# A change to a kernel

A Trainium2 kernel in raw Bass. Each change is traced through the code before it is run; then its result is given, and at the end why.

## The inputs

From the reference program:

~~~python
D_MODEL = 1024
BATCH = 1
SEQ = 256
DEPTH = 2
GRID_W = 64
CTX_LEN = 256
RMS_EPS = 1e-6
N_MOD = 9
D_FF = 2816
POOL_WINDOWS = (2, 4, 8, 16)
POOL_GROUPS = len(POOL_WINDOWS)
POOL_DIM = D_MODEL // 2
POOL_GROUP_DIM = POOL_DIM // POOL_GROUPS
MLA_HEADS = D_MODEL // 128
QK_NOPE_DIM = 64
QK_ROPE_DIM = 32
QK_HEAD_DIM = QK_NOPE_DIM + QK_ROPE_DIM
V_HEAD_DIM = 64
Q_LORA_RANK = 768
KV_LORA_RANK = 256
ROPE_AXIS_DIM = QK_ROPE_DIM // 2
ROPE_THETA = 10000.0
ATTN_SCALE = 1.0 / math.sqrt(QK_HEAD_DIM)
QBLOCK = 128
AB_IN_DIM = POOL_DIM + Q_LORA_RANK + KV_LORA_RANK + QK_ROPE_DIM
AB_OUT_DIM = POOL_DIM + MLA_HEADS * V_HEAD_DIM
CONV_DIM = D_MODEL
CONV_WIDTH = 3
N_EVEN = (DEPTH + 1) // 2
N_ODD = DEPTH // 2
kernel_name = 'hybrid_pool_mla_shortconv_dit_block'
_drawn_inputs = setup_inputs
def setup_inputs(seed: int = 0) -> dict:
    key = jax.random.key(seed)
    ks = jax.random.split(key, 24)
    def nrm(k, shape, scale):
        return jax.random.normal(k, shape, jnp.float32) * scale
    D, F = D_MODEL, D_FF
    return {
        'x': nrm(ks[0], (BATCH, SEQ, D), 1.0),
        'c': nrm(ks[1], (BATCH, D), 1.0),
        'ctx': nrm(ks[2], (BATCH, CTX_LEN, D), 1.0),
        'c_ctx': nrm(ks[3], (D,), 1.0),
        'norm_g': 1.0 + nrm(ks[4], (DEPTH, 3, D), 0.02),
        'w_mod': nrm(ks[5], (DEPTH, D, N_MOD * D), 0.5 * D ** -0.5),
        'b_mod': nrm(ks[6], (DEPTH, N_MOD * D), 0.02),
        'ffn_w_gate': nrm(ks[7], (DEPTH, 2, D, F), D ** -0.5),
        'ffn_w_up': nrm(ks[8], (DEPTH, 2, D, F), D ** -0.5),
        'ffn_w_down': nrm(ks[9], (DEPTH, 2, F, D), F ** -0.5),
        'ab_w_in': nrm(ks[10], (N_EVEN, D, AB_IN_DIM), D ** -0.5),
        'pool_w': nrm(ks[11], (N_EVEN, POOL_GROUPS, POOL_GROUP_DIM, POOL_GROUP_DIM), POOL_GROUP_DIM ** -0.5),
        'pool_scale': 1.0 + nrm(ks[12], (N_EVEN, POOL_DIM), 0.1),
        'q_norm_g': 1.0 + nrm(ks[13], (N_EVEN, Q_LORA_RANK), 0.02),
        'w_uq': nrm(ks[14], (N_EVEN, Q_LORA_RANK, MLA_HEADS * QK_HEAD_DIM), Q_LORA_RANK ** -0.5),
        'kv_norm_g': 1.0 + nrm(ks[15], (N_EVEN, KV_LORA_RANK), 0.02),
        'w_ukv': nrm(ks[16], (N_EVEN, KV_LORA_RANK, MLA_HEADS * (QK_NOPE_DIM + V_HEAD_DIM)), KV_LORA_RANK ** -0.5),
        'ab_w_out': nrm(ks[17], (N_EVEN, AB_OUT_DIM, D), AB_OUT_DIM ** -0.5),
        'conv_w_in': nrm(ks[18], (N_ODD, D, 3 * CONV_DIM), D ** -0.5),
        'conv_w': nrm(ks[19], (N_ODD, CONV_WIDTH, CONV_DIM), CONV_WIDTH ** -0.5),
        'conv_w_out': nrm(ks[20], (N_ODD, CONV_DIM, D), CONV_DIM ** -0.5),
        'final_norm_g': 1.0 + nrm(ks[21], (D,), 0.02),
    }
def setup_inputs(seed=0):
    import zlib
    import numpy as np
    out = dict(_drawn_inputs(seed))
    spreads = {}
    factors = {'ctx': 4.654,
     'norm_g': 3.898,
     'q_norm_g': 8.0,
     'w_uq': 2.669,
     'kv_norm_g': 8.0,
     'final_norm_g': 2.765}
    for name, (base, spread) in spreads.items():
        noise = np.random.default_rng([zlib.crc32(name.encode()), seed]).standard_normal(out[name].shape)
        drawn = base * np.exp(spread * noise) if base else spread * noise
        out[name] = __import__('jax').numpy.asarray(drawn.astype(out[name].dtype))
    for name, factor in factors.items():
        out[name] = (out[name] * factor).astype(out[name].dtype)
    return out
~~~

## The kernel

This version passes the check below. Parts that the changes do not touch are left out, as marked.

~~~python
import numpy as np
import concourse.bass as bass
from concourse import mybir
from contextlib import ExitStack
D, T, FF = 1024, 256, 2816
P = 128
KT = D // P
STEPS = FF // (2 * P)
BLOCK = 3
CH = 2048
RING = 3
MIX_CHUNKS, CONV_CHUNKS = 16, 16
HEADS, NOPE, ROPE, VD = 8, 64, 32, 64
QR, KVR = 768 // P, 256 // P
PAIRS = HEADS // 2
EPS = 1e-6
ATTN_SCALE = 1.0 / float(np.sqrt(NOPE + ROPE))
WINDOWS = (2, 4, 8, 16)
PAD = 8
PW = T + 2 * PAD
LAYERS, NMOD = 2, 9
HALVES = 2 * NMOD
HALF = 512
PARAM = {}
_at = 0
for _name, _n in (("norm_g", LAYERS * 3 * KT), ("b_mod", LAYERS * NMOD * KT), ("pool_scale", 4), ("q_norm_g", QR),
                  ("kv_norm_g", KVR), ("conv_w", 3 * KT), ("final_norm_g", KT), ("cond", 2 * KT)):
    PARAM[_name] = _at
    _at += _n
N_PARAM = _at
PASS = [0, 49, 82, 131]
MIX, CONV = 33, 115
N_CHUNKS = 164
START_HALVES = 4
MOD = {0: (4, 1, (0, 1, 2, 3, 4)), 1: (20, 2, (1, 4)), 2: (28, 2, (1, 4)), 3: (36, 0, ())}
BOTH = MOD[1][0]
TAKEN = {0: 1, "mix": 33, 1: 41, 2: 73, "conv": 105, 3: 113}
def mod_slot(p, position):
    first, ahead, positions = MOD[p]
    return first + ahead + positions.index(position), len(positions)
def ring(n, i=0):
    return n % RING, i + (n // RING + 1)
def conditions(half):
    return 2 if half < BOTH else 1
def mod_ops(half):
    return conditions(half) * KT
def mod_steps_before(half):
    return sum(mod_ops(h) for h in range(START_HALVES, half))
def build(nc, stream, w_mod, x_h, x_g, params, consts, inv_count, out):
    f32, f32r = mybir.dt.float32, mybir.dt.float32r
    ALU, ACT, AX = mybir.AluOpType, mybir.ActivationFunctionType, mybir.AxisListType
    ADD, SUB, MUL = ALU.add, ALU.subtract, ALU.mult
    place = [16512]
    def sb(name, shape, dt, at=None):
        size = 4 * int(np.prod(shape[1:]))
        if at is None:
            at = place[0]
            place[0] += (size + 31) // 32 * 32
        t = nc.alloc_sbuf_tensor_at(name, shape, dt, offset=at)
        where[name] = at
        return t
    where = {}
    raw = sb("raw", [P, RING, CH], f32)
    w_hi = sb("w_hi", [P, RING, CH], f32r)
    w_lo = sb("w_lo", [P, RING, CH], f32r)
    mod_raw = sb("mod_raw", [P, 2, 4, HALF], f32)
    resid = sb("resid", [P, 2, KT, T], f32)
    mod_acc = sb("mod_acc", [P, 2, HALF], f32)
    u_hi = sb("u_hi", [P, KT, 2 * T], f32r)
    u_lo = sb("u_lo", [P, KT, 2 * T], f32r)
    scratch = sb("scratch", [P, KT, T], f32)
    silu = sb("silu", [P, 4 * T], f32)
    prod = sb("prod", [P, 4 * T], f32)
    mix_hi = sb("mix_hi", [P, KT, T], f32r)
    mix_lo = sb("mix_lo", [P, KT, T], f32r)
    kvn_hi = sb("kvn_hi", [P, KVR, 2 * T], f32r)
    kvn_lo = sb("kvn_lo", [P, KVR, 2 * T], f32r)
    region_q = sb("cq", [P, 10 * T], f32)
    region_kv = sb("ckv_region", [P, 8 * T], f32)
    std = sb("std", [P, T], f32)
    rstd = sb("rstd", [P, T], f32)
    par = sb("par", [P, N_PARAM], f32)
    con = sb("con", [P, P + 2 * T], f32)
    ones = sb("ones", [P, P], f32)
    mod_out = sb("mod_out", [P, LAYERS * NMOD * KT, 2], f32)
    gain_scale = sb("gain_scale", [P, KT], f32)
    cond = sb("cond", [P, KT, 2], f32)
    eps = sb("eps", [P, 1], f32)
    table = sb("table", [P, 2], f32)
    stat = sb("stat", [P, 4, 16], f32)
    mod_sum = sb("mod_sum", [P, 4, 2], f32)
    assert place[0] <= nc.sbuf_usable_end, place[0]
    hid_hi = sb("hid_hi", [P, 2 * BLOCK, 2 * T], f32r, where["mix_hi"])
    hid_lo = sb("hid_lo", [P, 2 * BLOCK, 2 * T], f32r, where["mix_hi"] + 16 * BLOCK * T)
    start_mod = [sb(f"start_mod{n}", [P, 4, HALF], f32, at) for n, at in enumerate(
        [where["mod_raw"], where["mod_raw"] + 16 * HALF, where["mix_hi"], where["mix_hi"] + 16 * HALF,
         where["mix_hi"] + 32 * HALF, where["cq"], where["ckv_region"]])]
    start_mod.append(start_mod[1])
    cq = region_q[:, 0:QR * T].rearrange("p (k t) -> p k t", k=QR)
    q_f = sb("q_f", [P, 2 * T], f32, where["cq"])
    rope_a = sb("rope_a", [P, 2 * T], f32, where["cq"] + 8 * T)
    rope_b = sb("rope_b", [P, 2 * T], f32, where["cq"] + 16 * T)
    q_hi = sb("q_hi", [P, 2 * T], f32r, where["cq"] + 24 * T)
    q_lo = sb("q_lo", [P, 2 * T], f32r, where["cq"] + 32 * T)
    ckv = region_kv[:, 0:4 * T].rearrange("p (k t) -> p k t", k=KVR)
    ckv_sq = region_kv[:, 4 * T:8 * T].rearrange("p (k t) -> p k t", k=KVR)
    k_hi = sb("k_hi", [P, 2, 2 * T], f32r, where["ckv_region"])
    k_lo = sb("k_lo", [P, 2, 2 * T], f32r, where["ckv_region"] + 16 * T)
    context_sq = sb("context_sq", [P, KT, T], f32, where["mix_hi"])
    cq_sq = sb("cq_sq", [P, QR, T], f32, where["mix_hi"])
    inv_cnt = sb("inv_cnt", [P, 4, T], f32, where["mix_lo"])
    kv_std = sb("kv_std", [P, 2 * T], f32, where["scratch"])
    kv_rstd = sb("kv_rstd", [P, 2 * T], f32, where["scratch"] + 8 * T)
    kr_f = sb("kr_f", [P, 2 * T], f32, where["scratch"] + 16 * T)
    v_hi = sb("v_hi", [P, 2, 2 * T], f32r, where["scratch"])
    v_lo = sb("v_lo", [P, 2, 2 * T], f32r, where["scratch"] + 16 * T)
    qn_hi = sb("qn_hi", [P, QR, T], f32r, where["resid"] + 4 * KT * T)
    qn_lo = sb("qn_lo", [P, QR, T], f32r, where["resid"] + 4 * KT * T + 4 * QR * T)
    probs = [sb("probs0", [P, 2, 2 * T], f32, where["u_hi"] + 8 * QR * T),
             sb("probs1", [P, 2, 2 * T], f32, where["mod_raw"] + 32 * PW)]
    pt_hi = sb("pt_hi", [P, 2, 4, T], f32r, where["u_lo"])
    pt_lo = sb("pt_lo", [P, 2, 4, T], f32r, where["u_lo"] + 32 * T)
    pad_x = sb("pad_x", [P, 4, PW], f32, where["mod_raw"])
    win2 = sb("win2", [P, 4, PW], f32, where["mod_raw"] + 16 * PW)
    win4 = sb("win4", [P, 3, PW], f32, where["mod_raw"] + 32 * PW)
    win8 = sb("win8", [P, 2, PW], f32, where["mod_raw"] + 44 * PW)
    win16 = sb("win16", [P, 1, PW], f32, where["mod_raw"] + 52 * PW)
    start_row = sb("start_row", [2, 4, HALF], f32, where["silu"])
    p_hi = sb("p_hi", [P, 4, T], f32r, where["silu"])
    p_lo = sb("p_lo", [P, 4, T], f32r, where["silu"] + 16 * T)
    z_pad = sb("z_pad", [P, 2, T + 2], f32, where["scratch"])
    conv_1 = sb("conv_1", [P, 2, T], f32, where["scratch"] + 3072)
    conv_2 = sb("conv_2", [P, 2, T], f32, where["scratch"] + 5120)
    def col(name, k=0, n=1):
        return par[:, PARAM[name] + k:PARAM[name] + k + n]
    def shift(layer, kind, c, k=0, n=1, which=0):
        at = layer * NMOD * KT + (3 * kind + which) * KT + k
        return mod_out[:, at:at + n, c]
    JOINS = [(0, (0, 0)), (1, (0, 0)), (0, (0, 1)), (1, (0, 1)), (0, (0, 2)), (0, (1, 0)), (0, (1, 1)), (0, (1, 2)),
             (0, None)]
    RESULT = {2: 33, 3: 33, 4: 41, 5: 73, 6: 105, 7: 113, 8: 145}
    SQUARED = ((0, 2), (2, 4), (4, 6), (6, 7), (7, 8))
    KIND = [(0, 0), (0, 2), (1, 0), (1, 2)]
    ctx = ExitStack()
    with ctx:
        psum = ctx.enter_context(nc.psum_tensor("psum", [P, 8, 512], f32))
        F_GATE, F_UP, MODB, SSQ = 0, 2, 6, 7
        DOWN = (4, 5, 0, 1, 2, 3, 4, 5)
        GATE, UP = 4, 5
        def sem(name):
            return ctx.enter_context(nc.semaphore(name))
        raw_arrived = [sem(f"raw_arrived{s}") for s in range(RING)]
        hi_ready = sem("hi_ready")
        lo_ready = [sem(f"lo_ready{s}") for s in range(RING)]
        multiplied = sem("multiplied")
        mod_arrived = [sem("mod_arrived0"), sem("mod_arrived1")]
        start_arrived = [sem(f"start_arrived{n}") for n in range(2 * START_HALVES)]
        start_used = sem("start_used")
        start_rows, start_turned = sem("start_rows"), sem("start_turned")
        mod_reduced, mod_summed = sem("mod_reduced"), sem("mod_summed")
        mod_written = sem("mod_written")
        inputs_in = sem("inputs_in")
        context_in = sem("context_in")
        params_in = sem("params_in")
        consts_in = sem("consts_in")
        inv_in = sem("inv_in")
        consts_set = sem("consts_set")
        cond_ready = sem("cond_ready")
        acc_ready, taken, sq_done, ssq_done, std_done, rstd_done = (
            sem(n) for n in ("acc_ready", "taken", "sq_done", "ssq_done", "std_done", "rstd_done"))
        sq_summed = sem("sq_summed")
        t_done, u_hi_done, u_lo_done = sem("t_done"), sem("u_hi_done"), sem("u_lo_done")
        silu_done, prod_done, hid_hi_done, hid_lo_done = (
            sem(n) for n in ("silu_done", "prod_done", "hid_hi_done", "hid_lo_done"))
        dve_step, mod_step, tap_step = sem("dve_step"), sem("mod_step"), sem("tap_step")
        act_step = sem("act_step")
        pool_step = sem("pool_step")
        pad_zeroed, pool_copied, pooled, p_hi_done, p_lo_done = (
            sem(n) for n in ("pad_zeroed", "pool_copied", "pooled", "p_hi_done", "p_lo_done"))
        kv_sq_done, kv_ssq_done, kv_std_done, kv_t_done, kv_hi_done, kv_lo_done = (
            sem(n) for n in ("kv_sq_done", "kv_ssq_done", "kv_std_done", "kv_t_done", "kv_hi_done", "kv_lo_done"))
# ... lines 182 to 187 left out
        v_proj = sem("v_proj")
        scored, neg_max, exp_done, p_normal, p_turned, pt_hi_done, pt_lo_done = (
            sem(n) for n in ("scored", "neg_max", "exp_done", "p_normal", "p_turned", "pt_hi_done", "pt_lo_done"))
        pv_done, attn_hi_done, attn_lo_done = sem("pv_done"), sem("attn_hi_done"), sem("attn_lo_done")
        pool_hi_done, pool_lo_done = sem("pool_hi_done"), sem("pool_lo_done")
        c_copied, z_done, conv_done, conv_hi_done, conv_lo_done = (
            sem(n) for n in ("c_copied", "z_done", "conv_done", "conv_hi_done", "conv_lo_done"))
        stored = sem("stored")
        block = ctx.enter_context(nc.Block())
        def turned_hi(act, r, a):
            for b in range(2):
                n = 4 * r + 2 * a + b
                act.wait_ge(p_turned, n + 1)
                act.activation(pt_hi[:, a, 2 * b:2 * b + 2, :],
                               psum[:, 4 + 2 * a + b, :].rearrange("p (k t) -> p k t", k=2), ACT.Copy).then_inc(pt_hi_done, 1)
        def turned_lo(dve, r, a):
            for b in range(2):
                n = 4 * r + 2 * a + b
                dve.wait_ge(pt_hi_done, n + 1)
                dve.tensor_tensor(pt_lo[:, a, 2 * b:2 * b + 2, :],
                                  psum[:, 4 + 2 * a + b, :].rearrange("p (k t) -> p k t", k=2),
                                  pt_hi[:, a, 2 * b:2 * b + 2, :].bitcast(f32), SUB).then_inc(pt_lo_done, 1)
        @block.sync
        def _(sp):
            def load(n, i=0):
                slot, uses = ring(n, i)
                if n >= RING:
                    sp.wait_ge(lo_ready[slot], uses - 1)
                sp.dma_start(raw[:, slot, :], stream[i * RING + n]).then_inc(raw_arrived[slot], 16)
            def load_start_mod(half):
                for n in (2 * half, 2 * half + 1):
                    if n == 2 * START_HALVES - 1:
                        sp.wait_ge(start_used, 2)
                    sp.dma_start(start_mod[n][:, :, :], w_mod[n]).then_inc(start_arrived[n], 16)
            sp.dma_start(par[:, :], params).then_inc(params_in, 16)
            load_start_mod(0)
            sp.dma_start(resid[:, 0, :, :], x_h).then_inc(inputs_in, 16)
            load_start_mod(1)
            sp.dma_start(con[:, :], consts).then_inc(consts_in, 16)
            load(0)
            load_start_mod(2)
            load(1)
            load_start_mod(3)
            sp.dma_start(resid[:, 1, :, :], x_g).then_inc(context_in, 16)
            load(2)
            for kh in range(2):
                sp.wait_ge(start_used, (1, 2 * START_HALVES)[kh])
                sp.dma_start(mod_raw[:, kh, :, :], w_mod[2 * START_HALVES + kh]).then_inc(mod_arrived[kh], 16)
            with sp.Fori(0, 11) as i:
                for j in range(RING):
                    load(3 + j, i)
            sp.wait_ge(multiplied, MIX)
            sp.dma_start(inv_cnt[:, :, :], inv_count).then_inc(inv_in, 16)
            with sp.Fori(0, 4) as i:
                for j in range(RING):
                    load(36 + j, i)
            sp.wait_ge(p_lo_done, 1)
            sp.wait_ge(p_turned, 4 * PAIRS)
            for kh in range(2):
                sp.dma_start(mod_raw[:, kh, :, :], w_mod[MOD[1][0] * 2 + kh]).then_inc(mod_arrived[kh], 16)
            with sp.Fori(0, 38) as i:
                for j in range(RING):
                    load(48 + j, i)
            for n in (162, 163):
                load(n)
            for j in range(KT // 2):
                sp.wait_ge(t_done, 8 * KT + 2 * j + 2)
                sp.dma_start(out[:, 2 * j:2 * j + 2, :], scratch[:, 2 * j:2 * j + 2, :]).then_inc(stored, 16)
            sp.wait_ge(stored, 16 * (KT // 2))
        @block.scalar
        def _(act):
            def split_hi(n, i=0):
                slot, uses = ring(n, i)
                if n >= RING:
                    act.wait_ge(multiplied, i * RING + (n - RING + 1))
                act.wait_ge(raw_arrived[slot], uses * 16)
                act.activation(w_hi[:, slot, :], raw[:, slot, :], ACT.Copy).then_inc(hi_ready, 1)
            def fetch(func):
                act.activation(table[:, 0:1] if func == ACT.Silu else table[:, 1:2], eps[:, :], func)
            def load_mod(half, kh, i=0, per=1):
                act.wait_ge(mod_step, i * (per * mod_ops(half)) + (mod_steps_before(half) + mod_ops(half) // 2 * (kh + 1)))
                act.dma_start(mod_raw[:, kh, :, :],
                              w_mod[i * (2 * per) + (2 * half + 2 + kh)]).then_inc(mod_arrived[kh], 16)
            def square_stream(e, between=None):
                who = JOINS[e][0]
                if e == 0:
                    act.wait_ge(inputs_in, 16)
                else:
                    act.wait_ge(u_lo_done, KT * e)
                for j, (k, end) in enumerate(SQUARED):
                    if e >= 2:
                        act.wait_ge(taken, RESULT[e] - KT + end)
                    act.activation(scratch[:, k:end, :], resid[:, who, k:end, :], ACT.Square).then_inc(sq_done, 1)
                    if j == 1 and between is not None:
                        split_hi(between)
            def deviation(e):
                act.wait_ge(ssq_done, e + 1)
                if e > 0:
                    act.wait_ge(rstd_done, e)
                act.activation(std[:, :], psum[:, SSQ, 0:T], ACT.Sqrt, bias=eps[:, :],
                               scale=1.0 / D).then_inc(std_done, 1)
            def modulated_hi(e, between=None):
                who, norm = JOINS[e]
                for j in range(KT):
                    act.wait_ge(t_done, KT * e + j + 1)
                    act.activation(u_hi[:, j, who * T:who * T + T], scratch[:, j, :], ACT.Identity,
                                   bias=shift(*norm, who, j)).then_inc(u_hi_done, 1)
                    if j == 3 and between is not None:
                        split_hi(between)
                    if e == 0 and 2 <= j < 7:
                        k, end = SQUARED[j - 2]
                        if k == 0:
                            act.wait_ge(context_in, 16)
                        act.activation(context_sq[:, k:end, :], resid[:, 1, k:end, :], ACT.Square).then_inc(sq_done, 1)
            def silu_gate(p):
                if p == 0:
                    act.activation(silu[:, :].rearrange("p (a t) -> p a t", a=2), psum[:, F_GATE:F_GATE + 2, :],
                                   ACT.Silu).then_inc(silu_done, 1)
                else:
                    act.activation(silu[:, 0:2 * T], psum[:, F_GATE, :], ACT.Silu).then_inc(silu_done, 1)
            def hidden_hi(p, step, i=0):
                act.wait_ge(prod_done, i * BLOCK + (STEPS * p + step + 1))
                width = 2 * T if p == 0 else T
                at = step % BLOCK * 2
                act.activation(hid_hi[:, at:at + 2, 0:width], prod[:, 0:2 * width].rearrange("p (a t) -> p a t", a=2),
                               ACT.Copy).then_inc(hid_hi_done, 1)
            def ffn_pass(p):
                first, ahead, positions = MOD[p]
# ... lines 316 to 318 left out
                    def mod_load(position, kh):
                        if position in positions:
                            half, per = mod_slot(p, position)
                            load_mod(half, kh, i, per)
# ... lines 323 to 364 left out
            def ffn_step0(p):
                act.wait_ge(multiplied, PASS[p] + 1)
                silu_gate(p)
                split_hi(PASS[p] + 3)
                hidden_hi(p, 0)
                split_hi(PASS[p] + 4)
                if MOD[p][1] == 2:
                    for kh in range(2):
                        load_mod(MOD[p][0], kh)
            def pool_copy(i):
                if i > 0:
                    act.wait_ge(multiplied, MIX + i + 1)
                act.activation(pad_x[:, 2 * i:2 * i + 2, PAD:PAD + T],
                               psum[:, 4 + i, :].rearrange("p (a t) -> p a t", a=2), ACT.Copy).then_inc(pool_copied, 1)
            def query_copy(i, chunk, bank):
                act.wait_ge(multiplied, chunk + 1)
                view = psum[:, bank, :].rearrange("p (a t) -> p a t", a=2)
                act.activation(cq[:, 2 * i:2 * i + 2, :], view, ACT.Copy).then_inc(act_step, 1)
                act.activation(cq_sq[:, 2 * i:2 * i + 2, :], view, ACT.Square).then_inc(q_sq_done, 1)
            act.wait_ge(params_in, 16)
# ... lines 385 to 389 left out
            for half in range(START_HALVES):
                act.wait_ge(start_used, 2 * half + 2)
                act.activation(start_row[:, half, :], psum[0:2, half, :], ACT.Copy).then_inc(start_rows, 1)
                if 0 < half < 3:
                    split_hi(half - 1)
# ... lines 395 to 410 left out
            deviation(3)
            split_hi(MIX + 4)
            pool_copy(1)
            modulated_hi(3, MIX + 5)
            query_copy(0, MIX + 2, 2)
            query_copy(1, MIX + 3, 3)
            split_hi(MIX + 6)
            query_copy(2, MIX + 4, 4)
            act.wait_ge(q_ssq_done, 1)
            act.activation(std[:, :], psum[:, SSQ, 0:T], ACT.Sqrt, bias=eps[:, :],
                           scale=1.0 / (QR * P)).then_inc(q_std_done, 1)
            split_hi(MIX + 7)
            act.wait_ge(multiplied, MIX + 6)
            for i, bank in enumerate((6, 0)):
                act.activation(ckv[:, i, :], psum[:, bank, :], ACT.Copy).then_inc(act_step, 1)
                act.activation(ckv_sq[:, i, :], psum[:, bank, :], ACT.Square).then_inc(kv_sq_done, 1)
            for i in range(QR):
                act.wait_ge(q_t_done, i + 1)
                act.activation(qn_hi[:, i, :], cq_sq[:, i, :], ACT.Copy).then_inc(qn_hi_done, 1)
            act.wait_ge(kv_ssq_done, 1)
            act.wait_ge(u_lo_done, 4 * KT)
            act.activation(kv_std[:, :], psum[:, 5, :], ACT.Sqrt, bias=eps[:, :],
                           scale=1.0 / (KVR * P)).then_inc(kv_std_done, 1)
            split_hi(MIX + 8)
            for i in range(KVR):
                act.wait_ge(kv_t_done, i + 1)
                act.activation(kvn_hi[:, i, :], ckv_sq[:, i, :], ACT.Copy).then_inc(kv_hi_done, 1)
            fetch(ACT.Exp)
            act.wait_ge(kr_done, 1)
            act.wait_ge(kv_lo_done, KVR)
            for a in range(2):
                act.activation(k_hi[NOPE:NOPE + ROPE, a, :], kr_f[NOPE:NOPE + ROPE, :],
                               ACT.Copy).then_inc(kr_hi_done, 1)
            def projected_hi(r):
                for a in range(2):
                    act.wait_ge(k_proj, r + 1)
                    act.activation(k_hi[0:NOPE, a, :], psum[a * NOPE:a * NOPE + NOPE, 2, :], ACT.Copy).then_inc(k_hi_done, 1)
                if r == 0:
                    act.wait_ge(multiplied, MIX + 8)
                else:
                    act.wait_ge(v_proj, r)
                act.wait_ge(kr_lo_done, 2)
                act.activation(v_hi[:, r % 2, :], psum[:, 3, :], ACT.Copy).then_inc(v_hi_done, 1)
            def queries_hi(r):
                if r == 0:
                    act.wait_ge(q_proj, 1)
                else:
                    act.wait_ge(multiplied, MIX + 8 + r)
                if r > 0:
                    act.wait_ge(q_lo_done, r)
                act.activation(q_f[0:NOPE, :], psum[0:NOPE, 0, :], ACT.Copy).then_inc(q_nope, 1)
                act.wait_ge(q_nope, r + 1)
                act.wait_ge(q_roped, r + 1)
                act.activation(q_hi[0:NOPE + ROPE, :], q_f[0:NOPE + ROPE, :], ACT.Copy).then_inc(q_hi_done, 1)
            queries_hi(0)
            projected_hi(0)
            act.wait_ge(pooled, 1)
            act.activation(p_hi[:, :, :], win2[:, :, PAD:PAD + T], ACT.Copy).then_inc(p_hi_done, 1)
            split_hi(MIX + 9)
            for r in range(PAIRS):
                for a in range(2):
                    for qt in range(2):
                        n = 4 * r + 2 * a + qt
                        act.wait_ge(neg_max, n + 1)
                        if r > 0:
                            act.wait_ge(p_turned, 4 * (r - 1) + 2 * a + 2)
                        act.activation(probs[a][:, qt, :], psum[:, 4 + 2 * a + qt, :], ACT.Exp,
                                       bias=stat[:, 0, n:n + 1], scale=ATTN_SCALE,
                                       accum_out=stat[:, 1, n:n + 1]).then_inc(exp_done, 1)
                if r + 1 < PAIRS:
                    split_hi(MIX + 10 + r)
                if r + 1 < PAIRS:
                    projected_hi(r + 1)
                for a in range(2):
                    turned_hi(act, r, a)
                if r + 1 < PAIRS:
                    queries_hi(r + 1)
                if r + 2 == PAIRS:
                    split_hi(MIX + 13)
                    act.wait_ge(multiplied, MIX + 12)
                    for g in range(4):
                        act.activation(mix_hi[:, g, :], psum[:, 1 + g // 2, (g % 2) * T:(g % 2) * T + T], ACT.Identity,
                                       scale=col("pool_scale", g)).then_inc(pool_hi_done, 1)
                act.wait_ge(pv_done, r + 1)
                for a in range(2):
                    act.activation(mix_hi[a * VD:a * VD + VD, 4 + r, :], psum[a * VD:a * VD + VD, 3, a * T:a * T + T],
                                   ACT.Copy).then_inc(attn_hi_done, 1)
                if r + 2 == PAIRS:
                    split_hi(MIX + 14)
            for n in range(MIX + 15, MIX + 17):
                split_hi(n)
            fetch(ACT.Sqrt)
            square_stream(4, MIX + 17)
            deviation(4)
            modulated_hi(4)
            split_hi(PASS[1] + 2)
            ffn_step0(1)
            ffn_pass(1)
            square_stream(5)
            deviation(5)
            split_hi(PASS[2] + 1)
            modulated_hi(5)
            split_hi(PASS[2] + 2)
            ffn_step0(2)
            ffn_pass(2)
            square_stream(6)
            deviation(6)
            split_hi(CONV + 1)
            modulated_hi(6)
            split_hi(CONV + 2)
            with act.Fori(0, KT // 2) as i:
                act.wait_ge(multiplied, i * RING + (CONV + 1))
                act.activation(silu[:, 0:2 * T], psum[:, GATE, :], ACT.Copy).then_inc(c_copied, 1)
                split_hi(CONV + 3, i)
                split_hi(CONV + 4, i)
                split_hi(CONV + 5, i)
                act.wait_ge(conv_done, i + 1)
                act.activation(mix_hi[:, bass.ds(i * 2, 2), :], prod[:, 0:2 * T].rearrange("p (a t) -> p a t", a=2),
                               ACT.Copy).then_inc(conv_hi_done, 1)
            for n in range(CONV + 15, CONV + 17):
                split_hi(n)
            fetch(ACT.Sqrt)
            square_stream(7, CONV + 17)
            deviation(7)
            modulated_hi(7)
            split_hi(PASS[3] + 2)
            ffn_step0(3)
            ffn_pass(3)
            square_stream(8)
            deviation(8)
        @block.vector
        def _(dve):
            steps = [0]
            def settle(ins):
                steps[0] += 1
                ins.then_inc(dve_step, 1)
                dve.wait_ge(dve_step, steps[0])
            def split_lo(n, i=0):
                slot, uses = ring(n, i)
                dve.wait_ge(hi_ready, i * RING + (n + 1))
                dve.tensor_tensor(w_lo[:, slot, :], raw[:, slot, :], w_hi[:, slot, :].bitcast(f32),
                                  SUB).then_inc(lo_ready[slot], 1)
            def add_squares(e, k):
                if k in (4, 5):
                    j = k - 3
                    dve.wait_ge(sq_done, len(SQUARED) * e + j + 1)
                    ins = dve.tensor_tensor(scratch[:, 0:2, :], scratch[:, 0:2, :], scratch[:, 2 * j:2 * j + 2, :], ADD)
                    if j == 1:
                        settle(ins)
                    else:
                        ins.then_inc(sq_summed, 1)
            def gather(which):
                first_chunk, norm = {"mix": (MIX + 12, (0, 1)), "conv": (CONV + 12, (1, 1))}[which]
                dve.wait_ge(taken, TAKEN[which])
                for k in range(KT):
                    if k % 2 == 0:
                        dve.wait_ge(multiplied, first_chunk + k // 2 + 1)
                    dve.scalar_tensor_tensor(resid[:, 0, k, :], psum[:, k // 2, k % 2 * T:k % 2 * T + T],
                                             shift(*norm, 0, k, 1, 2), resid[:, 0, k, :], MUL, ADD).then_inc(taken, 1)
                    if which == "mix" and k == 1:
                        split_lo(MIX + 15)
                    add_squares({"mix": 4, "conv": 7}[which], k)
            def gather_down(p, k, i=0, last=False):
# ... lines 574 to 591 left out
            def inverse_rms(e):
                dve.wait_ge(std_done, e + 1)
                dve.reciprocal(rstd[:, :], std[:, :]).then_inc(rstd_done, 1)
            def modulate(e):
# ... lines 596 to 608 left out
                def scaled(j):
                    dve.scalar_tensor_tensor(scratch[:, j, :], resid[:, who, j, :], gain[:, j:j + 1],
                                             rstd[:, :], MUL, MUL).then_inc(t_done, 1)
                scaled(0)
                for j in range(KT):
# ... lines 614 to 619 left out
                    dve.scalar_tensor_tensor(u_lo[:, j, at], scratch[:, j, :], shift(*norm, who, j),
                                             u_hi[:, j, at].bitcast(f32), ADD, SUB).then_inc(u_lo_done, 1)
            def write_mod(half, i=0, per=1):
                done = i * per + (half - START_HALVES + 1)
                dve.wait_ge(mod_reduced, done)
                for c in range(conditions(half)):
                    last = dve.reduce_sum(mod_sum[:, :, c], psum[:, MODB + c, :].rearrange("p (k q) -> p k q", k=4), AX.X)
                last.then_inc(mod_summed, 1)
                dve.wait_ge(mod_summed, done)
                for c in range(conditions(half)):
                    last = dve.tensor_tensor(mod_out[:, bass.ds(i * (4 * per) + half * 4, 4), c], mod_sum[:, :, c],
                                             par[:, bass.ds(i * (4 * per) + (half * 4 + PARAM["b_mod"]), 4)], ADD)
                last.then_inc(mod_written, 1)
                dve.wait_ge(mod_written, i * per + (half - START_HALVES + 2))
            def sum_mod(half, i=0, per=1):
                base, conds = mod_steps_before(half), conditions(half)
                for kt in range(KT):
# ... lines 637 to 639 left out
                    for c in range(conds):
                        at = base + kt * conds + c
                        w = mod_raw[:, kh, k, :]
                        if kt == 0:
                            ins = dve.tensor_scalar(mod_acc[:, c, :], w, cond[:, kt, c:c + 1], None, MUL)
# ... lines 645 to 663 left out
            def ffn_pass(p):
                first, ahead, positions = MOD[p]
                b = PASS[p] + 2
                with dve.Fori(0, 3) as i:
                    k = i * 3
                    def split(j):
                        if p > 0 and (b + j) % RING == 1:
                            split_lo(b + j, k)
                    def modulation(position):
                        if position in positions:
                            half, per = mod_slot(p, position)
                            write_mod(half - 1, i, per)
                            sum_mod(half, i, per)
# ... lines 677 to 731 left out
            settle(dve.reciprocal(rstd[:, :], std[:, :]))
            for i in range(QR):
                dve.scalar_tensor_tensor(cq_sq[:, i, :], cq[:, i, :], col("q_norm_g", i), rstd[:, :],
                                         MUL, MUL).then_inc(q_t_done, 1)
# ... lines 736 to 751 left out
            def projected_lo(r):
                for a in range(2):
                    dve.wait_ge(k_hi_done, 2 * r + 2)
                    dve.tensor_tensor(k_lo[0:NOPE, a, :], psum[a * NOPE:a * NOPE + NOPE, 2, :], k_hi[0:NOPE, a, :].bitcast(f32),
                                      SUB).then_inc(k_lo_done, 1)
                dve.wait_ge(v_hi_done, r + 1)
                dve.tensor_tensor(v_lo[:, r % 2, :], psum[:, 3, :], v_hi[:, r % 2, :].bitcast(f32),
                                  SUB).then_inc(v_lo_done, 1)
            def queries_lo(r):
                if r == 0:
                    dve.wait_ge(q_proj, 1)
                else:
                    dve.wait_ge(multiplied, MIX + 8 + r)
                dve.tensor_tensor(rope_a[rope_rows, :], psum[rope_rows, 0, :], con[rope_rows, P:P + 2 * T], MUL)
                settle(dve.tensor_tensor(rope_b[rope_rows, :], psum[swap_rows, 0, :], con[swap_rows, P:P + 2 * T], MUL))
                dve.tensor_tensor(q_f[rope_rows, :], rope_a[rope_rows, :], rope_b[rope_rows, :],
                                  ADD).then_inc(q_roped, 1)
                dve.wait_ge(q_hi_done, r + 1)
                dve.tensor_tensor(q_lo[0:NOPE + ROPE, :], q_f[0:NOPE + ROPE, :], q_hi[0:NOPE + ROPE, :].bitcast(f32),
                                  SUB).then_inc(q_lo_done, 1)
            queries_lo(0)
            projected_lo(0)
            for r in range(PAIRS):
                for n in range(4 * r, 4 * r + 4):
                    dve.wait_ge(scored, n + 1)
# ... lines 777 to 779 left out
                for a in range(2):
                    for qt in range(2):
                        n = 4 * r + 2 * a + qt
                        dve.wait_ge(exp_done, n + 1)
                        settle(dve.reciprocal(stat[:, 3, n:n + 1], stat[:, 1, n:n + 1]))
                        dve.tensor_scalar(probs[a][:, qt, :], probs[a][:, qt, :], stat[:, 3, n:n + 1], None,
                                          MUL).then_inc(p_normal, 1)
                if r + 1 < PAIRS:
                    projected_lo(r + 1)
                for a in range(2):
                    turned_lo(dve, r, a)
                if r + 1 < PAIRS:
                    queries_lo(r + 1)
                if r + 2 == PAIRS:
                    for g in range(4):
                        dve.wait_ge(pool_hi_done, g // 2 * 2 + 2)
# ... lines 796 to 822 left out
                def tap(a, d):
                    return par[:, bass.ds(i * 6 + (PARAM["conv_w"] + 3 * a + d), 1)]
# ... lines 825 to 844 left out
            modulate(8)
        @block.gpsimd
        def _(pool):
            steps = [0]
            def settle(ins):
                steps[0] += 1
                ins.then_inc(pool_step, 1)
                pool.wait_ge(pool_step, steps[0])
            def split_lo(n, i=0):
                slot, uses = ring(n, i)
                pool.wait_ge(hi_ready, i * RING + (n + 1))
                pool.tensor_tensor(w_lo[:, slot, :], raw[:, slot, :], w_hi[:, slot, :].bitcast(f32),
                                   SUB).then_inc(lo_ready[slot], 1)
            def add_squares(e):
                pool.wait_ge(sq_done, len(SQUARED) * (e + 1))
                settle(pool.tensor_tensor(scratch[:, 0:4, :], scratch[:, 0:4, :], scratch[:, 4:8, :], ADD))
                pool.tensor_tensor(scratch[:, 0:2, :], scratch[:, 0:2, :], scratch[:, 2:4, :], ADD).then_inc(sq_summed, 1)
            def pass_lo(p):
                split_lo(PASS[p] + 3)
                split_lo(PASS[p] + 4)
                with pool.Fori(0, 9) as i:
                    for n in range(PASS[p] + 5, PASS[p] + 8):
                        if p == 0 or n % RING != 1:
                            split_lo(n, i)
                for n in range(PASS[p] + 32, min(PASS[p] + 35, N_CHUNKS)):
                    split_lo(n)
            add_squares(0)
            for n in range(RING):
                split_lo(n)
            pass_lo(0)
            pool.wait_ge(mod_step, mod_steps_before(BOTH))
            pool.memset(pad_x[:, :, :], 0.0).then_inc(pad_zeroed, 1)
            split_lo(MIX + 2)
            add_squares(3)
            for n in range(MIX + 3, MIX + 8):
                split_lo(n)
            for i in range(QR):
                pool.wait_ge(qn_hi_done, i + 1)
                pool.tensor_tensor(qn_lo[:, i, :], cq_sq[:, i, :], qn_hi[:, i, :].bitcast(f32),
                                  SUB).then_inc(qn_lo_done, 1)
            for i in range(KVR):
                pool.wait_ge(kv_hi_done, i + 1)
                pool.tensor_tensor(kvn_lo[:, i, :], ckv_sq[:, i, :], kvn_hi[:, i, :].bitcast(f32),
                                   SUB).then_inc(kv_lo_done, 1)
            split_lo(MIX + 8)
            pool.wait_ge(pool_copied, 2)
            settle(pool.tensor_tensor(win2[:, :, 1:PW], pad_x[:, :, 0:PW - 1], pad_x[:, :, 1:PW], ADD))
            settle(pool.tensor_tensor(win4[:, :, 2:PW - 1], win2[:, 1:4, 1:PW - 2], win2[:, 1:4, 3:PW], ADD))
            settle(pool.tensor_tensor(win8[:, :, 4:PW - 3], win4[:, 1:3, 2:PW - 5], win4[:, 1:3, 6:PW - 1], ADD))
            settle(pool.tensor_tensor(win16[:, :, 8:PW - 7], win8[:, 1:2, 4:PW - 11], win8[:, 1:2, 12:PW - 3], ADD))
            pool.wait_ge(inv_in, 16)
            inner = slice(PAD, PAD + T)
            for g, w in enumerate((win2[:, 0, :], win4[:, 0, :], win8[:, 0, :], win16[:, 0, :])):
                last = pool.tensor_tensor(win2[:, g, inner], w[:, inner], inv_cnt[:, g, :], MUL)
            settle(last)
            pool.tensor_tensor(win2[:, :, inner], win2[:, :, inner], pad_x[:, :, inner], SUB).then_inc(pooled, 1)
            pool.wait_ge(p_hi_done, 1)
            pool.tensor_tensor(p_lo[:, :, :], win2[:, :, inner], p_hi[:, :, :].bitcast(f32), SUB).then_inc(p_lo_done, 1)
            split_lo(MIX + 9)
            for n in range(MIX + 10, MIX + 19):
                if n != MIX + 15:
                    split_lo(n)
            pass_lo(1)
            split_lo(PASS[2] + 2)
            pass_lo(2)
            for n in range(CONV + 2, CONV + 6):
                split_lo(n)
            with pool.Fori(0, 3) as i:
                for j in range(RING):
                    split_lo(CONV + 6 + j, i)
            for n in range(CONV + 15, CONV + 19):
                split_lo(n)
            pass_lo(3)
        @block.tensor
        def _(pe):
            def three(out, w_at, x_at, first, last, shared=False, start=None):
                begin = first if start is None else start
                pe.matmul(out, w_at[0], x_at[0], start=begin, stop=False, skip_group_check=shared)
                pe.matmul(out, w_at[0], x_at[1], start=False, stop=False, skip_group_check=shared)
                return pe.matmul(out, w_at[1], x_at[0], start=False, stop=last, skip_group_check=shared)
            def weights(slot, at):
                return w_hi[:, slot, at:at + P], w_lo[:, slot, at:at + P]
            def arrived(n, i=0):
                slot, uses = ring(n, i)
                pe.wait_ge(lo_ready[slot], uses)
                return slot
            def stream_in(k, who, width=T):
                at = slice(who * T, who * T + width)
                return u_hi[:, k, at], u_lo[:, k, at]
            def project(n, bank, who, i=0, fresh=None):
                slot = arrived(n, i)
                if fresh is None:
                    for a in range(2):
                        for k in range(KT):
                            last = three(psum[:, bank, a * T:a * T + T], weights(slot, k * 256 + a * P),
                                         stream_in(k, who), k == 0, k == KT - 1)
                else:
                    for k in range(KT):
                        pe.wait_ge(u_lo_done, KT * fresh + k + 1)
                        for a in range(2):
                            last = three(psum[:, bank, a * T:a * T + T], weights(slot, k * 256 + a * P),
                                         stream_in(k, who), k == 0, k == KT - 1, True, k == 0 and a == 0)
                last.then_inc(multiplied, 1)
            def ffn_project(p, n, bank, i=0, fresh=None):
                if p > 0:
                    project(n, bank, 0, i, fresh)
                    return
                slot = arrived(n, i)
                for a in range(2):
                    for k in range(KT):
                        last = three(psum[:, bank + a, :], weights(slot, k * 256 + a * P), stream_in(k, 0, 2 * T),
                                     k == 0, k == KT - 1)
                last.then_inc(multiplied, 1)
            def down(p, n, tiles, i=0, middle=None):
                width = 2 * T if p == 0 else T
                step = STEPS * p + (3 if tiles == 6 else STEPS)
# ... lines 961 to 992 left out
            def sum_squares(e):
                pe.wait_ge(sq_summed, e + 1)
                tiles = (0, 1) if e in (0, 1, 3) else (0, 1, 6, 7)
                for j in tiles:
                    if j >= 6:
                        pe.wait_ge(sq_done, len(SQUARED) * e + j - 2)
                    last = pe.matmul(psum[:, SSQ, 0:T], ones[:, :], (context_sq if e == 1 else scratch)[:, j, :],
                                     start=j == 0, stop=j == tiles[-1])
                last.then_inc(ssq_done, 1)
            def reduce_mod(half, i=0, per=1):
                pe.wait_ge(mod_step, i * (per * mod_ops(half)) + mod_steps_before(half + 1))
                for c in range(conditions(half)):
                    for k in range(4):
                        last = pe.transpose(psum[:, MODB + c, k * P:k * P + P], mod_acc[:, c, k * P:k * P + P], con[:, 0:P])
                last.then_inc(mod_reduced, 1)
            def ffn_step0(p, fresh):
                project(PASS[p], F_GATE, 0, fresh=fresh)
                project(PASS[p] + 1, F_UP, 0)
            def ffn_step(p, b, step, i=0, c=0):
                pe.wait_ge(silu_done, i * BLOCK + (STEPS * p + step))
                if step == 3:
                    pe.wait_ge(taken, i * KT + (TAKEN[p] + 4))
                ffn_project(p, b, F_GATE, i * 3 if step < STEPS - 1 else 0)
                pe.wait_ge(prod_done, i * BLOCK + (STEPS * p + step))
                if step == 3:
                    pe.wait_ge(taken, i * KT + (TAKEN[p] + 6))
                ffn_project(p, b + 1, F_UP, i * 3 if step < STEPS - 1 else 0)
# ... lines 1020 to 1023 left out
                    def reduced(position):
                        if position in positions:
                            half, per = mod_slot(p, position)
                            reduce_mod(half - 1, i, per)
# ... lines 1028 to 1082 left out
            for a, bank in enumerate((6, 0)):
# ... lines 1084 to 1086 left out
                if a == 0:
                    for i in range(QR):
                        if i % 2 == 0:
                            pe.wait_ge(q_sq_done, i // 2 + 1)
                        q_last = pe.matmul(psum[:, SSQ, 0:T], ones[:, :], cq_sq[:, i, :], start=i == 0, stop=i == QR - 1)
                    q_last.then_inc(q_ssq_done, 1)
            last.then_inc(multiplied, 1)
# ... lines 1094 to 1103 left out
            def project_pair(r):
                slot = arrived(MIX + 7 + r)
                kv_at = QR * 256
                if r == 0:
                    pe.wait_ge(kv_lo_done, KVR)
# ... lines 1109 to 1126 left out
            def project_queries(r):
                slot = arrived(MIX + 7 + r)
                if r > 0:
                    pe.wait_ge(q_lo_done, r)
                for a in range(2):
                    for k in range(QR):
                        if r == 0 and a == 0:
                            pe.wait_ge(qn_lo_done, k + 1)
                        last = three(psum[:, 0, a * T:a * T + T], weights(slot, k * 256 + a * P),
                                     (qn_hi[:, k, :], qn_lo[:, k, :]), k == 0, k == QR - 1)
                last.then_inc(q_proj if r == 0 else multiplied, 1)
            def score_pair(r):
# ... lines 1139 to 1151 left out
            def turn_pair(r):
                for a in range(2):
                    pe.wait_ge(p_normal, 4 * r + 2 * a + 2)
                    for b in range(2):
                        for kt in range(2):
                            for qt in range(2):
                                at = kt * T + qt * P
                                key = (2 * b + kt) * P
                                last = pe.transpose(psum[:, 4 + 2 * a + b, at:at + P], probs[a][:, qt, key:key + P],
                                                    con[:, 0:P])
                        last.then_inc(p_turned, 1)
            def attend_pair(r):
                pe.wait_ge(v_lo_done, min(r + 2, PAIRS))
                for a in range(2):
                    for kt in range(4):
                        pe.wait_ge(pt_lo_done, 4 * r + 2 * a + kt // 2 + 1)
                        last = three(psum[:, 3, a * T:a * T + T],
                                     (v_hi[:, r % 2, kt * P:kt * P + P], v_lo[:, r % 2, kt * P:kt * P + P]),
                                     (pt_hi[:, a, kt, :], pt_lo[:, a, kt, :]), kt == 0, kt == 3)
                last.then_inc(pv_done, 1)
# ... lines 1172 to 1187 left out
            score_pair(0)
            for r in range(PAIRS):
                if r + 1 < PAIRS:
                    project_pair(r + 1)
                    turn_pair(r)
                    project_queries(r + 1)
                    attend_pair(r)
                    if r + 2 == PAIRS:
                        slot = arrived(MIX + 11)
                        pe.wait_ge(p_lo_done, 1)
                        pe.wait_ge(k_lo_done, 2 * PAIRS)
                        for g in range(4):
                            last = three(psum[:, 1 + g // 2, (g % 2) * T:(g % 2) * T + T], weights(slot, g * P),
                                         (p_hi[:, g, :], p_lo[:, g, :]), True, True)
                        last.then_inc(multiplied, 1)
                    score_pair(r + 1)
# ... lines 1204 to 1233 left out
def _tiles(a):
    return a.reshape(a.shape[0] // P, P, a.shape[1]).transpose(1, 0, 2)
def _ffn_chunks(gate, up, down):
    gate, up, down = _tiles(gate), _tiles(up), _tiles(down)
    chunks = []
    for block in range(0, STEPS, BLOCK):
        last = min(block + BLOCK, STEPS)
        for s in range(block, last):
            chunks += [w[:, :, 256 * s:256 * s + 256].reshape(P, CH) for w in (gate, up)]
        w = down[:, 2 * block:2 * last].reshape(P, 2 * (last - block), KT, P).transpose(0, 2, 1, 3).reshape(P, -1)
        chunks += [w[:, c:c + CH] for c in range(0, w.shape[1], CH)]
    return chunks
def _column_chunks(w):
    w = _tiles(w)
    return [np.ascontiguousarray(w[:, :, c:c + 256]).reshape(P, CH) for c in range(0, w.shape[2], 256)]
def _padded(w):
    w = w.reshape(P, -1)
    return np.concatenate([w, np.zeros((P, CH - w.shape[1]), w.dtype)], axis=1)
def _swap(w):
    return np.concatenate([w[..., 8:16], w[..., 0:8], w[..., 24:32], w[..., 16:24]], axis=-1)
def kernel(**inputs):
# ... lines 1255 to 1259 left out
    kr = _tiles(np.concatenate([np.zeros((D, NOPE), w_in.dtype), kr_in, _swap(kr_in)], axis=1))
    w_uq = a["w_uq"][0].reshape(QR * P, HEADS, NOPE + ROPE)
    w_uq = np.concatenate([w_uq, _swap(w_uq[:, :, NOPE:])], axis=2)
    w_ukv = a["w_ukv"][0].reshape(KVR * P, HEADS, NOPE + VD)
    heads = []
    for r in range(PAIRS):
        q = _tiles(w_uq[:, 2 * r:2 * r + 2].reshape(QR * P, 256)).reshape(P, QR * 256)
        pair = w_ukv[:, 2 * r:2 * r + 2]
        pair = np.stack([pair[:, :, :NOPE], pair[:, :, NOPE:]], axis=1)
# ... lines 1269 to 1284 left out
    def feature_major(x):
        return np.ascontiguousarray(x.reshape(T, KT, P).transpose(2, 1, 0))
    def columns(v):
        return v.reshape(-1, P).T
# ... lines 1289 to 1311 left out
    aps = [nc.dram_tensor(k, v.shape, mybir.dt.from_np(v.dtype), kind="ExternalInput").ap() for k, v in arrays.items()]
    result = nc.dram_tensor("out_h", (P, KT, T), mybir.dt.float32, kind="ExternalOutput").ap()
# ... lines 1314 to 1317 left out
~~~

## The check

Each version is built for the chip and then run in the instruction-level simulator with its race detector on. The run must end, and the outputs must be finite and agree with the reference within bounds. A version can fail by a data race, a semaphore race, a deadlock, NaN or inf, wrong values, a read of memory that it has not written, or a refusal by the build. The simulator fills memory that was never written with NaN and refuses most reads of bytes that still belong to an earlier tile.

## Change 1, to the kernel above

~~~diff
--- before.py
+++ after.py
@@ -464,8 +464,6 @@
                 act.activation(q_hi[0:NOPE + ROPE, :], q_f[0:NOPE + ROPE, :], ACT.Copy).then_inc(q_hi_done, 1)
             queries_hi(0)
             projected_hi(0)
-            act.wait_ge(pooled, 1)
-            act.activation(p_hi[:, :, :], win2[:, :, PAD:PAD + T], ACT.Copy).then_inc(p_hi_done, 1)
             split_hi(MIX + 9)
             for r in range(PAIRS):
                 for a in range(2):
@@ -495,6 +493,9 @@
                 for a in range(2):
                     act.activation(mix_hi[a * VD:a * VD + VD, 4 + r, :], psum[a * VD:a * VD + VD, 3, a * T:a * T + T],
                                    ACT.Copy).then_inc(attn_hi_done, 1)
+                if r == 0:
+                    act.wait_ge(pooled, 1)
+                    act.activation(p_hi[:, :, :], win2[:, :, PAD:PAD + T], ACT.Copy).then_inc(p_hi_done, 1)
                 if r + 2 == PAIRS:
                     split_hi(MIX + 14)
             for n in range(MIX + 15, MIX + 17):
@@ -898,10 +899,11 @@
                 last = pool.tensor_tensor(win2[:, g, inner], w[:, inner], inv_cnt[:, g, :], MUL)
             settle(last)
             pool.tensor_tensor(win2[:, :, inner], win2[:, :, inner], pad_x[:, :, inner], SUB).then_inc(pooled, 1)
+            split_lo(MIX + 9)
+            split_lo(MIX + 10)
             pool.wait_ge(p_hi_done, 1)
             pool.tensor_tensor(p_lo[:, :, :], win2[:, :, inner], p_hi[:, :, :].bitcast(f32), SUB).then_inc(p_lo_done, 1)
-            split_lo(MIX + 9)
-            for n in range(MIX + 10, MIX + 19):
+            for n in range(MIX + 11, MIX + 19):
                 if n != MIX + 15:
                     split_lo(n)
             pass_lo(1)
~~~

### Trace

1. The diff by hunk.
   - Scalar, before the pair loop: removes `act.wait_ge(pooled, 1)` and the `p_hi` activation (reads `win2`, writes `p_hi` over `silu`, increments `p_hi_done`).
   - Scalar, pair loop: both lines return under `if r == 0`, after the `attn_hi_done` activations.
   - Gpsimd: `split_lo(MIX + 9)` and `split_lo(MIX + 10)` now stand between the `pooled` increment and `pool.wait_ge(p_hi_done, 1)`. The later loop starts at `MIX + 11`.

2. Are chunks still split once and in order? Gpsimd does 42 and 43, then 44 to 51 without 48, which is `MIX + 15` and belongs to the vector engine's `gather`. Each slot's `lo_ready` rises in the same sequence. The `n != MIX + 15` test closes this.

3. Can the new order deadlock? `split_lo(MIX + 9)` needs `hi_ready` 43, given by `split_hi(MIX + 9)` just before the loop. `split_lo(MIX + 10)` needs 44, given by `split_hi(MIX + 10 + r)` at r=0. The latter waits for `multiplied >= 41`, part of the unchanged flow. Neither needs `p_hi_done`.
   `p_hi_done` now needs `pv_done >= 1`, so `attend_pair(0)`. Before it the tensor engine runs `project_pair(1)` on `arrived(MIX + 8)`, `turn_pair(0)` and `project_queries(1)`. Chunk 41 is split before the pooling block.
   At r=1 `arrived(MIX + 9)` is supplied before the `p_hi_done` wait. At r=2 chunk 43 is too, and `arrived(MIX + 11)` and `p_lo_done` follow once r=0 is over. At r=3 no new pair is projected. No cycle appears in the printed lines.

4. Is `p_hi` correct and intact at its new place? `win2` covers bytes 4352 to 8703 of `mod_raw` (PW = 272). `probs1` starts at 32*272 = 8704, so it leaves `win2` alone. `p_hi` covers all of `silu` and `p_lo` covers `prod`; their next FFN use is after the pairs. The tensor engine waits for `p_lo_done` before reading either. The `mod_raw` reload waits for `p_lo_done` and `p_turned`. These close the moved read and write.

5. The removed wait also stood before every `probs` write. What shares bytes with `probs[1]`? It has shape [P, 2, 512] f32, 4096 bytes, so it covers 8704 to 12799.
   - `win4`: 8704 to 11967, a full overlap.
   - `win8`: 11968 to 14143, overlap from 11968 to 12799, inside its group 0 (11968 to 13055).
   - `win16`: starts at 14144, no overlap.

6. Who uses those bytes? Gpsimd writes `win4` and `win8`, then in the g loop reads `win4[:, 0, :]` and `win8[:, 0, :]` for `win2[:, g, inner]`. Its next increments are the private `pool_step` from `settle(last)` and then `pooled`.
   Scalar at r=0, a=1, qt=0 has n=2. It waits for `neg_max >= 3`, skips the `p_turned` wait because r is 0, and writes `probs[1][:, 0, :]`, bytes 8704 to 10751. With qt=1 it writes 10752 to 12799.

7. Could another chain order the pooling before these writes? `neg_max` comes from the vector engine after `scored`, which comes from `score_pair(0)`. The printed inputs of that work include the `lo_ready` of chunk `MIX + 7`, `kv_lo_done`, `qn_lo_done`, `k_lo_done` and `q_lo_done`. The three gpsimd ones among them are incremented before the pooling block.
   `split_hi(MIX + 9)` needs `multiplied >= 40` and a raw load. That load is chunk 42, which waits for the lo split of chunk 39, again before pooling. `split_lo(MIX + 8)` also precedes pooling. The banks shared with the pool copies are handed over through `pool_copied`, which is the start of pooling and not its end.
   Parts of `score_pair`, `project_pair` and the vector code around it are left out. No printed line there waits for `pooled`.

8. Does the next gpsimd order help? `pooled` is waited for only after `pv_done >= 1` at r=0, behind all four exponentials. The vector engine's normalising write of `probs[1]` needs only `exp_done`, so it is equally unordered with the window operations. The Trainium skill's overview calls unsynchronised concurrent access to the same memory by two engines a real hazard, since they are independent processors. A late window sum would also read or overwrite probabilities, but the missing order exists whatever the timing.

9. Another place: `inv_cnt` lies in `mix_lo` tiles 0 to 3, and the attention results go to tiles 4 and up; the pooled result comes through `p_lo_done`. That closes.

10. Forecast: no deadlock and no wrong moved read was found. The fault met first is the unordered scalar write of `probs[1]` against gpsimd's reads and writes of `win4` and `win8`, formerly ordered by the removed `pooled` wait. A race detector should report it at pair 0; only an unseen wait in the omitted lines could cover it.

Verdict before the run: it fails with a data race (chance of passing: 8 in 100).

### Result

The version failed with a data race.

~~~text
RaceCondition: Single-core race (core 0)
WRITE(probs1_105) without proper synchronization with prior op READ(win4_110) which is Pool instruction #63, but this WRITE is only synchronized with Pool instructions through #59.
Prior Instruction I-3592 :  PL TensorTensor wait:S[pool_step]>=4 out=[dt.float32@win8_111_set+4:[[544, 128], [272, 2], [1, 265]]] in=[dt.float32@win4_110_set+274:[[816, 128], [272, 2], [1, 265]], dt.float32@win4_110_set+278:[[816, 128], [272, 2], [1, 265]]] op=AluOpType.add  update:S[pool_step]++1
Current Instruction I-701 : ACT Activation wait:S[neg_max]>=3 out=[dt.float32@probs1_105_set:[[1024, 128], [1, 512]], dt.float32@stat_76_set+18:[[64, 128], [1, 1]]] in=[dt.float32@psum_set+3072:[[4096, 128], [1, 512]], dt.float32@stat_76_set+2:[[64, 128], [1, 1]], 0.10206207261596577, 0] func=ActivationFunctionType.Exp  update:S[exp_done]++1
~~~

## Trying a fix

Steps 5 to 7 found this. I-701, `neg_max` >= 3, is the n=2 exponential into `probs1`; I-3592, Pool #63, is the `win8` sum reading `win4` after `pool_step` 4. The scalar engine is ordered only through Pool #59. A `pooled` wait must precede that write.

~~~diff
--- before.py
+++ after.py
@@ -471,4 +471,6 @@
                         n = 4 * r + 2 * a + qt
                         act.wait_ge(neg_max, n + 1)
+                        if n == 2:
+                            act.wait_ge(pooled, 1)
                         if r > 0:
                             act.wait_ge(p_turned, 4 * (r - 1) + 2 * a + 2)
~~~

The increment of `pooled` follows the settled window sums, so both `probs[1]` writes of pair 0 come after every use of `win4` and `win8`; later pairs follow in program order. The `p_hi` activation stays moved. No count changes. Pooling needs only earlier scalar work, so the wait closes no cycle in the printed lines. The remaining risk is a second overlap or wait in left-out lines, which the race report stopped short of. Chance of passing: 91 in 100.

The patched version passed the check.

The pass shows that the check finds no second fault in the patched version, left-out lines included, and that the added wait does not deadlock it; the patched version was not run on a chip. The patch cures the fault and keeps the move, giving up only overlap of pooling with pair 0's `probs[1]` exponentials and the scalar work after them. The later `pooled` wait is now redundant. "Pooling needs only earlier scalar work" is false: `pool.wait_ge(inv_in, 16)` also needs a sync-queue load.

## Why change 1 failed

Before the change, scalar ran `act.wait_ge(pooled, 1)` ahead of the pair loop, so every window sum had finished before the first `Exp` that writes `probs`; that wait protected `probs1` as well as `p_hi`. The deciding rule comes from the message and the Trainium skill's overview: engines run independently, and unsynchronised access to the same memory is a real hazard. A chip could mix probabilities into the window sums, or window sums into the probabilities (not run).

The trace in hindsight. The forecast was right. Steps 5 to 7 decided it and hold: the byte map, the `Exp` that waits for no pooling, and the search for another chain. Steps 3 and 7 left a doubt over the omitted lines of `score_pair` and `project_pair`. The failing run settles it for the ordering, since no unseen wait covers the pair. It does not settle step 3's freedom from deadlock; the patched version, which kept the moved lines and passed, shows it for that version.

To carry over. When a wait is moved later on a queue, list every SBUF read and write it used to precede and compare their byte ranges, across tiles that share memory, with those that the awaited engine, and the work it had itself waited for, still use. Where they overlap and either side writes, something else, such as another wait or an explicit drain, must order the two. Here the moved activation was safe, and the `probs1` write left behind was not.
